# A change to a kernel

A Trainium2 kernel in Tile. Each change is traced through the code before it is run; then its result is given, and at the end why.

## The inputs

From the reference program:

~~~python
D_MODEL = 1024
BATCH = 1
SEQ = 512
DEPTH = 1
D_CONV = 1024
CONV_K = 31
D_RNN = 1280
LRU_HEADS = 16
LRU_BLOCK = D_RNN // LRU_HEADS
LRU_CONV_K = 4
LRU_C = 8.0
D_FF = ((int(math.ceil(8 * D_MODEL / 3)) + 255) // 256) * 256
IN_SPLITS = (2 * D_CONV, D_RNN, D_RNN, D_MODEL, D_MODEL)
D_IN = sum(IN_SPLITS)
EPS = 1e-6
D_FF_2 = 2816
N_MOD = 9
GLA_HEADS = 4
GLA_DK = D_MODEL // 2
GLA_DV = D_MODEL
GLA_HK = GLA_DK // GLA_HEADS
GLA_HV = GLA_DV // GLA_HEADS
GLA_RANK = 16
GLA_TAU = 16.0
GLA_CHUNK = 64
FOX_HEADS = 16
FOX_HD = D_MODEL // FOX_HEADS
FOX_W = FOX_HEADS * FOX_HD
Q_BLOCK = 128
SPLITS = (GLA_DK, GLA_DK, GLA_DV, GLA_RANK, GLA_DV, FOX_W, FOX_W, FOX_W, FOX_HEADS, D_MODEL, D_MODEL)
IN_COLS = 2 * GLA_DK + 2 * GLA_DV + GLA_RANK + 3 * FOX_W + FOX_HEADS + 2 * D_MODEL
_drawn_inputs = setup_inputs
def setup_inputs(seed=0):
    out = dict(first_inputs(seed))
    for name, value in second_inputs(seed + 1).items():
        if name != "x":
            out[name + "_2"] = value
    return out
def setup_inputs(seed=0):
    import zlib
    import numpy as np
    out = dict(_drawn_inputs(seed))
    spreads = {}
    factors = {'norm1_g': 4.742,
     'b_in': 2.683,
     'conv_dw_b': 10.443,
     'conv_ln_g': 28.54,
     'conv_ln_b': 29.64,
     'conv_b_out': 20.989,
     'lru_conv_b': 3.307,
     'lru_ba': 29.467,
     'lru_bx': 25.29,
     'norm2_g': 11.569,
     'norm_f_g': 2.668,
     'g_post_2': 3.064,
     'b_a_2': 4.912,
     'b_f_2': 52.408,
     'g_gla_2': 64.879,
     'w_pb_2': 4.3}
    for name, (base, spread) in spreads.items():
        noise = np.random.default_rng([zlib.crc32(name.encode()), seed]).standard_normal(out[name].shape)
        drawn = base * np.exp(spread * noise) if base else spread * noise
        out[name] = __import__('jax').numpy.asarray(drawn.astype(out[name].dtype))
    for name, factor in factors.items():
        out[name] = (out[name] * factor).astype(out[name].dtype)
    return out
~~~

## The kernel

This version passes the check below. Parts that the changes do not touch are left out, as marked.

~~~python
from collections import deque
from contextlib import ExitStack
import numpy as np
import concourse.bass as bass
import concourse.tile as tile
from concourse import mybir
from concourse.masks import make_identity
F32 = mybir.dt.float32
F32R = mybir.dt.float32r
BF16 = mybir.dt.bfloat16
U8 = mybir.dt.uint8
I32 = mybir.dt.int32
AF = mybir.ActivationFunctionType
ALU = mybir.AluOpType
AX = mybir.AxisListType
P = 128
T = 512
D = 1024
KT = D // P
NFF = 2816 // P
NRNN = 1280 // P
EPS = 1e-6
FULL = (0, T)
HALVES = ((0, T // 2), (T // 2, T))
_COLS = [
# ... lines 26 to 30 left out
COL = {}
# ... lines 32 to 35 left out
NCOL = _n
def lru_rows(m, k):
    return {m: (0, 0, 0), m - 1: (1, 0, 64), m + 1: (1, 64, 0)}[k]
def build(tc, I, O, dbg=None):
    nc = tc.nc
    ctx = ExitStack()
    PS = bass.MemoryType.PSUM
    cp = ctx.enter_context(tc.tile_pool(name="cp", bufs=1))
    wp = ctx.enter_context(tc.tile_pool(name="wp", bufs=1))
    sp = ctx.enter_context(tc.tile_pool(name="sp", bufs=1))
    ap = ctx.enter_context(tc.tile_pool(name="ap", bufs=1))
    pp = ctx.enter_context(tc.tile_pool(name="pp", bufs=1, space=PS))
    NA = 67
    NST, NHI, NLO = 5, 5, 5
    LA_D, LA_P = 4, 4
    NKEEP = {"w_mix_out": 3, "w_out": 3, "ffn_w2": 2}
    uid = [0]
    def nm(s):
        uid[0] += 1
        return f"{s}_{uid[0]}"
    def at(dt=F32, n="a"):
        return ap.tile([P, T], dt, tag="a", bufs=NA, name=nm(n))
    def small(w=4, n="s", dt=F32):
        return sp.tile([P, 8], dt, tag="s", bufs=24, name=nm(n))[:, :w]
    def pmm():
        return pp.tile([P, T], F32, tag="mm", bufs=3, name=nm("mm"))
    def pax():
        return pp.tile([P, T], F32, tag="ax", bufs=5, name=nm("ax"))
    act = nc.scalar.activation
    V = nc.vector
    G = nc.gpsimd
    mm = nc.tensor.matmul
    pcol = cp.tile([P, NCOL], F32, name="pcol")
    nc.gpsimd.dma_start(pcol, I["pcol"])
    def col(name, j=0, w=1):
        c = COL[name] + j
        return pcol[:, c:c + w]
    ident = cp.tile([P, P], F32, name="ident")
    make_identity(nc, ident)
    ones = cp.tile([P, P], F32, name="ones")
    G.memset(ones, 1.0)
    steps = []
    def add(units, fn, own=0.0, frac=1.0):
        us = sum(u[2] * u[3] / P * 0.647 * frac for u in units if u[0] == "w")
        steps.append((units, fn, us - own))
    def wunits(name, m, ktiles, cut):
        out, k = [], 0
        for c in cut:
            out.append(("w", I[name][m][:, k:k + c, :], c, P, (name, m, k)))
            k += c
        assert k == ktiles
        return out
    def split(src, hi, lo, eng=None):
        act(hi, src, AF.Copy)
        (eng or V).tensor_tensor(lo, src, hi, ALU.subtract)
    def mm3(out, whi, wlo, xh, xl, start, stop):
        mm(out, whi, xh, start=start, stop=False)
        mm(out, whi, xl, start=False, stop=False)
        mm(out, wlo, xh, start=False, stop=stop)
    def gemm(out, W, rhs, r=FULL, k0=0, K=None, M=P):
        K = len(rhs) if K is None else K
        k = k0
        for hi, lo, kc in W:
            for c in range(kc):
                h, l = rhs[k]
                mm3(out, hi[c][:, :M], lo[c][:, :M], h[:, r[0]:r[1]], l[:, r[0]:r[1]], k == 0, k == K - 1)
                k += 1
    bg = deque()
    credit = [0.0]
    NEXT = object()
    def later(us, fn):
        bg.append((us, fn))
    def runbg(us):
        credit[0] = min(credit[0] + us, 8.0)
        while bg and (bg[0] is NEXT or credit[0] >= 0.5 * bg[0][0]):
            it = bg.popleft()
            if it is NEXT:
                break
            credit[0] -= it[0]
            it[1]()
        if not bg:
            credit[0] = min(credit[0], 0.0)
    def flush(W=None):
        while bg:
            it = bg.popleft()
            if it is not NEXT:
                it[1]()
        credit[0] = 0.0
    deferred, now = [], [0]
    def defer(n, fn):
        deferred.append((now[0] + n, fn))
    def run_deferred(limit=None):
        due = [d for d in deferred if limit is None or d[0] <= limit]
        deferred[:] = [d for d in deferred if not (limit is None or d[0] <= limit)]
        for _, fn in due:
            fn()
    ones1 = ones[:, 0:1]
    def rstat(pc, accs, r):
        nt = (r[1] - r[0]) // P
        for i, acc in enumerate(accs):
            for j in range(nt):
                mm(pc[:, i * nt + j:i * nt + j + 1], acc[:, r[0] + P * j:r[0] + P * (j + 1)], ones1,
                   start=True, stop=True)
    def rsqrt(a, nt):
        y, t = small(nt), small(nt)
        V.tensor_scalar(t.bitcast(I32), a.bitcast(I32), 1, None, ALU.arith_shift_right)
        V.tensor_scalar(y.bitcast(I32), t.bitcast(I32), -1, 0x5F3759DF, ALU.mult, ALU.add)
        for _ in range(3):
            V.tensor_tensor(t, y, y, ALU.mult)
            V.scalar_tensor_tensor(t, t, -0.5, a, ALU.mult, ALU.mult)
            V.scalar_tensor_tensor(y, t, 1.5, y, ALU.add, ALU.mult)
        return y
    def bcast(y, nt):
        return bcast2(diag(y, nt), nt)
    def diag(y, nt):
        dg = at(n="dg").rearrange("p (n t) -> p n t", t=P)[:, :nt]
        V.tensor_tensor(dg, ident.unsqueeze(1).to_broadcast([P, nt, P]),
                        y.unsqueeze(2).to_broadcast([P, nt, P]), ALU.mult)
        return dg
    def bcast2(dg, nt):
        R = pax()
        mm(R[:, :nt * P], ones, dg.rearrange("p n t -> p (n t)"), start=True, stop=True)
        return R[:, :nt * P]
    def rms_diag(acc, r, scale=1.0 / D):
        nt = (r[1] - r[0]) // P
        pc = pax()
        rstat(pc, [acc], r)
        a = small(nt)
        V.tensor_scalar(a, pc[:, :nt], scale, EPS, ALU.mult, ALU.add)
        return diag(rsqrt(a, nt), nt)
    def rms_rows(acc, r, scale=1.0 / D):
        return bcast2(rms_diag(acc, r, scale), (r[1] - r[0]) // P)
    def sumsq(acc, src, r, first, scale=1.0, eng=None):
        eng = eng or V
        if first:
            act(acc[:, r[0]:r[1]], src, AF.Square, scale=scale)
        else:
            t = at(n="sq")
            act(t[:, r[0]:r[1]], src, AF.Square, scale=scale)
            eng.tensor_tensor(acc[:, r[0]:r[1]], acc[:, r[0]:r[1]], t[:, r[0]:r[1]], ALU.add)
    def pairs(n):
        return [(at(F32R, "hi"), at(F32R, "lo")) for _ in range(n)]
    def rs(t, r):
        return t[:, r[0]:r[1]]
    dcol = {}
    def derive(name, w, fn):
        t = cp.tile([P, w], F32, name="d_" + name)
        fn(t)
        dcol[name] = t
        return t
    def half(src, w):
        return lambda t: V.tensor_scalar(t, col(src, 0, w), 0.5, None, ALU.mult)
# ... lines 188 to 191 left out
    def mk_decay(t):
        lam = col("lru_lambda", 0, 10)
        e, w, w2, s = (cp.tile([P, 10], F32, name=nm("lam")) for _ in range(4))
# ... lines 195 to 211 left out
    mods = cp.tile([P, 72], F32, name="mods")
    crow = cp.tile([P, D], F32, name="crow")
    gp = cp.tile([P, 24], F32, name="gp")
    gq = cp.tile([P, 24], F32, name="gq")
    gfp = cp.tile([P, 8], F32, name="gfp")
# ... lines 217 to 222 left out
        def fn(W):
            w = W[0][:, 0]
            if n == 0:
                ada["c"] = crow
                nc.gpsimd.dma_start(crow, I["c_2"].partition_broadcast(P))
                act(crow, crow, AF.Silu)
            V.scalar_tensor_tensor(w, w, 1.0, crow, ALU.mult, ALU.mult, accum_out=mods[:, n:n + 1])
        add([("raw", I["w_ada"][n], 1, D)], fn, own=1.2)
    X = [at(n=f"x{m}") for m in range(KT)]
    for m in range(KT):
        nc.sync.dma_start(X[m], I["x"][m])
    H = {}
    def start_norm(W):
# ... lines 236 to 238 left out
        R = rms_rows(acc, FULL)
# ... lines 240 to 249 left out
    start_norm(None)
    def delay(acc, u, d, w, b, first=False):
        if d == 0:
            V.tensor_scalar(acc, u, w, b, ALU.mult, ALU.add)
        elif first:
            V.memset(acc[:, 0:d], 0.0)
            V.tensor_scalar(acc[:, d:], u[:, :T - d], w, None, ALU.mult)
        else:
            V.scalar_tensor_tensor(acc[:, d:], u[:, :T - d], w, acc[:, d:], ALU.mult, ALU.add)
    CV = [None] * KT
    def glu_step(m):
        st = {}
        def fa(W):
            pa = pmm()
            gemm(pa, W, H["h"])
            st["a"] = at(n="ga")
            act(st["a"], pa, AF.Identity, bias=col("b_in", m))
# ... lines 267 to 273 left out
            def taps(d0, d1):
                def f():
                    if d0 == 0:
                        cv["p"] = [pax(), pax()]
                    for d in range(d0, d1):
                        w = dcol["hdw"][:, m * 31 + 30 - d:m * 31 + 31 - d]
                        acc = cv["p"][d % 2]
                        delay(acc, u, d, w, col("conv_dw_b", m), first=d < 2)
                return f
            def total():
                CV[m] = at(n="cv")
                act(CV[m], cv["p"][0], AF.Copy)
                V.tensor_tensor(CV[m], CV[m], cv["p"][1], ALU.add)
# ... lines 287 to 292 left out
    def conv_sum(m):
        if m == 1:
            H["cs"] = at(n="lnm")
            G.tensor_tensor(H["cs"], CV[0], CV[1], ALU.add)
        elif m > 1:
            G.tensor_tensor(H["cs"], H["cs"], CV[m], ALU.add)
    XB = [None] * NRNN
    XBP = [None] * NRNN
    XBN = [None] * NRNN
    def rx_step(j):
        def fn(W):
            pz = pmm()
            gemm(pz, W, H["h"])
            z, xb = at(n="rx"), at(n="xb")
            act(z, pz, AF.Identity, bias=col("b_in", 16 + j))
            for d in range(4):
                delay(xb, z, d, col("lru_conv_w", j * 4 + 3 - d), col("lru_conv_b", j))
            XB[j] = xb
            def parts():
                XBP[j] = (at(F32R, "xbh"), at(F32R, "xbl"))
                split(xb, *XBP[j])
            def sides(m):
                XBN[m] = (at(F32R, "xnh"), at(F32R, "xnl"))
                for q in range(2):
                    for k in (m - 1, m + 1):
                        if m // 5 == k // 5:
                            _, to, fr = lru_rows(m % 5, k % 5)
                            nc.sync.dma_start(XBN[m][q][to:to + 64].bitcast(F32),
                                              XBP[k][q][fr:fr + 64].bitcast(F32))
            defer(2, parts)
            for m in (j - 1, j) if j % 5 == 4 else (j - 1,) if j % 5 else ():
                defer(3, lambda m=m: sides(m))
        add(wunits("w_in", 16 + j, KT, [8]), fn, own=2.7)
    GT = {}
# ... lines 327 to 329 left out
        def fn(W):
            (hi, lo, kc), = W
            for q, nmq in ((0, "hba"), (1, "hbx")):
                pg = pmm()
                mm3(pg, hi[2 * q], lo[2 * q], *XBP[j], True, False)
                xh, xl = (t[side] for t in XBN[j])
                mm3(pg, hi[2 * q + 1][side], lo[2 * q + 1][side], xh, xl, False, True)
                th = at(n="gt")
                act(th, pg, AF.Tanh, bias=dcol[nmq][:, j:j + 1], scale=0.5)
                GT[q, j] = th
            r, ith = GT[0, j], GT[1, j]
            tt = at(n="tt")
            act(tt, r, AF.Tanh, bias=pdec[:, j:j + 1], scale=pdec[:, j:j + 1])
            act(r, r, AF.Exp, bias=ndec[:, j:j + 1], scale=ndec[:, j:j + 1])
            a2 = at(n="a2")
            act(a2, r, AF.Square)
            V.scalar_tensor_tensor(tt, a2, 1.0, tt, ALU.add, ALU.mult)
            V.scalar_tensor_tensor(XB[j], ith, 1.0, XB[j], ALU.add, ALU.mult)
            GT[2, j] = tt
        add([("w", I["lru_w"][j], 4, P)], fn, own=1.2)
    def scan_step(g):
        def fn(W):
            for m in range(5):
                j = g * 5 + m
                act(GT[2, j], GT[2, j], AF.Sqrt, scale=0.25)
            for m in range(5):
                j = g * 5 + m
                V.tensor_tensor(XB[j], XB[j], GT[2, j], ALU.mult)
                V.tensor_tensor_scan(XB[j], GT[0, j], XB[j], 0.0, ALU.mult, ALU.add)
        add([], fn, own=6.0)
    HB = [None] * NRNN
    def rg_step(j):
        def fn(W):
            pz = pmm()
            gemm(pz, W, H["h"])
            ge = at(n="ge")
            act(ge, pz, AF.Gelu_apprx_tanh, bias=col("b_in", 26 + j))
            V.tensor_tensor(ge, ge, XB[j], ALU.mult)
            HB[j] = (at(F32R, "hbh"), at(F32R, "hbl"))
            split(ge, *HB[j])
        add(wunits("w_in", 26 + j, KT, [8]), fn, own=1.2)
# ... lines 371 to 376 left out
    YB = [None] * KT
    def yb_step(m):
        st = {}
        def fz(W):
            pz = pmm()
            gemm(pz, W, H["h"])
            th = at(n="thb")
            act(th, pz, AF.Tanh, bias=dcol["hb_in"][:, 44 + m:45 + m], scale=0.5)
            st["th"] = th
        def fy(W):
            py = pmm()
            gemm(py, W, HB)
            V.scalar_tensor_tensor(st["th"], st["th"], 1.0, py, ALU.add, ALU.mult)
            YB[m] = st["th"]
# ... lines 391 to 395 left out
    def ln_mean():
        pc = pax()
        rstat(pc, [H["cs"]], FULL)
        y = small(4)
        V.tensor_scalar(y, pc[:, :4], 1.0 / D, None, ALU.mult)
        H["mean"] = bcast(y, 4)
        H["lnv"] = at(n="lnv")
    def ln_var(m):
        V.tensor_tensor(CV[m], CV[m], H["mean"], ALU.subtract)
        sumsq(H["lnv"], CV[m], FULL, m == 0)
    def ln_rstd():
        H["lnr"] = rms_rows(H["lnv"], FULL)
    def ln_out(m):
        V.tensor_tensor(CV[m], CV[m], H["lnr"], ALU.mult)
        act(CV[m], CV[m], AF.Silu, bias=col("conv_ln_b", m), scale=col("conv_ln_g", m))
        U2.append((at(F32R, "u2h"), at(F32R, "u2l")))
        split(CV[m], *U2[m])
    def ln_push(W):
        later(0.9, ln_mean)
        for m in range(KT):
            later(1.2, lambda m=m: ln_var(m))
        later(3.0, ln_rstd)
        for m in range(KT):
            later(1.2, lambda m=m: ln_out(m))
# ... lines 420 to 424 left out
    def ga_step(m):
        def fn(W):
            pz = pmm()
            gemm(pz, W, H["h"])
            TA[m] = at(n="tha")
            act(TA[m], pz, AF.Tanh, bias=dcol["hb_in"][:, 36 + m:37 + m], scale=0.5)
        add(wunits("w_in", 36 + m, KT, [8]), fn)
    def ya_step(m):
        def fn(W):
            py = pmm()
            gemm(py, W, U2)
            y = at(n="ya")
            act(y, py, AF.Identity, bias=col("conv_b_out", m))
            V.scalar_tensor_tensor(y, TA[m], 1.0, y, ALU.add, ALU.mult)
            V.tensor_tensor(y, y, YB[m], ALU.add)
            hi, lo = at(F32R, "m1h"), at(F32R, "m1l")
            act(hi, y, AF.Copy, scale=0.5)
            V.scalar_tensor_tensor(lo, y, 0.5, hi, ALU.mult, ALU.subtract)
            M1.append((hi, lo))
# ... lines 444 to 452 left out
    def frac(r):
        return (r[1] - r[0]) / T
    def product(name, src, cuts, done, ms, r, own, back=False, between=None):
        st = {}
        K = sum(cuts)
        todo = []
        k0 = 0
# ... lines 460 to 465 left out
        for m, k0, c in todo:
            count[m] += 1
            n = count[m]
            def fn(W, m=m, k0=k0, c=c, n=n):
                if n == 1:
                    st[m] = pmm()
                (hi, lo, _), = W
                for k in range(c):
                    h, l = src[k0 + k]
                    mm3(rs(st[m], r), hi[k], lo[k], rs(h, r), rs(l, r), n == 1 and k == 0,
                        n == len(cuts) and k == c - 1)
                if n == len(cuts):
                    done(rs(st[m], r), m, r)
# ... lines 479 to 497 left out
    def acc_sumsq(key, src, m, r, scale=1.0):
        if key not in H:
            H[key] = at(n="acc")
            H[key, "seen"] = set()
        seen = H[key, "seen"]
        first = all(t not in seen for t in range(r[0], r[1], T // 2))
        seen.update(range(r[0], r[1], T // 2))
        sumsq(H[key], src, r, first, scale=scale)
    def mix_done(ps, m, r):
        V.tensor_tensor(rs(X[m], r), rs(X[m], r), ps, ALU.add)
        acc_sumsq("acc", rs(X[m], r), m, r)
    def normed(r, R, pre):
        def grp(m0):
            def f():
                ts = []
                for m in range(m0, m0 + 4):
                    t = at(n="ht")
                    pre(m, rs(t, r), R[0])
                    ts.append(t)
                for m in range(m0, m0 + 4):
                    post_split(m, rs(ts[m - m0], r), r)
            return f
        return [(3.3, grp(0)), (3.3, grp(4))]
    SH = [None]
    def post_split(m, t, r):
        h, l = H["h"][m]
        h, l = rs(h, r), rs(l, r)
        if SH[0] is None:
            split(t, h, l)
        else:
            sh = SH[0](m)
            act(h, t, AF.Identity, bias=sh)
            V.scalar_tensor_tensor(l, t, sh, h, ALU.add, ALU.subtract)
    def n2_half(r):
        R = [None]
        def f0():
            if r[0] == 0:
                H["h"] = M1
            R[0] = rms_rows(H["acc"], r)
        def pre(m, t, R):
            V.scalar_tensor_tensor(t, rs(X[m], r), col("norm2_g", m), R, ALU.mult, ALU.mult)
        def end():
            if r[1] == T:
                del H["acc"]
                SH[0] = lambda m: mods[:, m:m + 1]
        return [(1.3, f0)] + normed(r, R, pre) + [(0.0, end)]
    CUT22 = [8, 7, 7]
    NH = 6
    NF = 4
    def ffn_pair(u, PF, j, r, back=False, between=None):
        st = {}
        def fin():
            s = rs(st["s"], r)
            V.tensor_tensor(s, s, rs(st["u"], r), ALU.mult)
            if j >= len(PF):
                PF.append((at(F32R, "pfh"), at(F32R, "pfl")))
            h, l = PF[j]
            split(s, rs(h, r), rs(l, r))
        def fg(W):
            pg = pmm()
            gemm(rs(pg, r), W, H["h"], r)
            st["s"] = at(n="fs")
            act(rs(st["s"], r), rs(pg, r), AF.Silu)
            if back:
                fin()
        def fu(W):
            st["u"] = pmm()
            gemm(rs(st["u"], r), W, H["h"], r)
            if not back:
                fin()
        ug, uu = u(j)
        two = [(ug, fg), (uu, fu)]
        for i, (w, f) in enumerate(two[::-1] if back else two):
            add([w], f, frac=frac(r), own=1.2 * frac(r) if i else 0.0)
            if between:
                between()
    def ffn_first(u, PF):
        def f(r):
            for j in range(NH):
                ffn_pair(u, PF, j, r) if r[0] == 0 else ffn_pair(u, PF, NH - 1 - j, r, True)
        return f
    def ffn_rest(u, PF, between=None):
        ffn_first(u, PF)(HALVES[1])
        for j in range(NH, NFF):
            ffn_pair(u, PF, j, FULL, between=between)
    PF1, PF2, PF3 = [], [], []
    u1 = lambda j: wunits("ffn_w1", j, KT, [8]) + wunits("ffn_w3", j, KT, [8])
    u2 = lambda j: wunits("w_gu1", j, KT, [8]) + wunits("w_gu1", NFF + j, KT, [8])
    u3 = lambda j: wunits("w_gu2", j, KT, [8]) + wunits("w_gu2", NFF + j, KT, [8])
    boundary("w_mix_out", M1, [8], mix_done, 0, n2_half, ffn_first(u1, PF1))
    def ada_between():
        H["ada"] = H.get("ada", 0.0) + 1.75
        while H["ada"] >= 1.0:
            H["ada"] -= 1.0
            ada_step()
    ffn_rest(u1, PF1, ada_between)
    def mods_done(W):
        V.tensor_tensor(mods, mods, col("b_ada_2", 0, 72), ALU.add)
        for i in range(3):
            c = slice(8 * i, 8 * i + 8)
            V.scalar_tensor_tensor(gp[:, c], mods[:, 24 * i + 8:24 * i + 16], 1.0, col("g_pre_2", 8 * i, 8),
                                   ALU.add, ALU.mult)
            V.scalar_tensor_tensor(gq[:, c], mods[:, 24 * i + 16:24 * i + 24], 0.5 if i != 1 else 1.0,
                                   col("g_post_2", 8 * i, 8), ALU.mult, ALU.mult)
        V.tensor_tensor(gfp, gp[:, 0:8], col("norm_f_g", 0, 8), ALU.mult)
    def ffn1_done(ps, m, r):
        V.tensor_tensor(rs(X[m], r), rs(X[m], r), ps, ALU.add)
        acc_sumsq("acc", rs(X[m], r), m, r)
        acc_sumsq("acc2", rs(X[m], r), m, r, scale=col("norm_f_g", m))
    def nf_half(r):
        R, R1 = [None], [None]
# ... lines 609 to 624 left out
        def pre(m, t, R):
            V.scalar_tensor_tensor(t, rs(X[m], r), gfp[:, m:m + 1], R, ALU.mult, ALU.mult)
        def xs():
            for m in range(KT):
                V.scalar_tensor_tensor(rs(X[m], r), rs(X[m], r), col("norm_f_g", m), R1[0], ALU.mult, ALU.mult)
            if r[1] == T:
                del H["acc"], H["acc2"]
        return [(2.5, f0)] + normed(r, R, pre) + [(3.2, xs)]
    def ada_rest():
        ada_step()
        if ada["n"] == 72 and "end" not in ada:
            ada["end"] = True
            add([], mods_done)
    boundary("ffn_w2", PF1, CUT22, ffn1_done, NF, nf_half, ffn_first(u2, PF2), ada_rest)
    assert "end" in ada
    def y_done(i, ps, m, r):
        if "Y" not in H:
            H["Y"] = [None] * KT
        if H["Y"][m] is None:
            H["Y"][m] = at(n="y")
        act(rs(H["Y"][m], r), ps, AF.Copy, scale=gq[:, 8 * i + m:8 * i + m + 1])
        acc_sumsq("accy", ps, m, r)
    def post_half(i, src, last=False):
        def epi(r):
            Y = H["Y"]
            Ry, R = [None], [None]
            nt = (r[1] - r[0]) // P
            def f0():
                Ry[0] = rms_diag(H["accy"], r)
            def upd(m0):
                def f():
                    for m in range(m0, m0 + 2):
                        y, x = rs(Y[m], r), rs(X[m], r)
                        V.tensor_tensor(y, y, Ry[0], ALU.mult)
                        V.tensor_tensor(x, x, y, ALU.add)
                        if last:
                            nc.sync.dma_start(O["out"][m][:, r[0]:r[1]], x)
                        else:
                            acc_sumsq("accx", x, m, r)
                return f
            def f2():
                if r[0] == 0:
                    H["h"] = src[:KT]
                    SH[0] = lambda m: mods[:, 24 * (i + 1) + m:24 * (i + 1) + m + 1]
                R[0] = rms_diag(H["accx"], r)
            def f1():
                Ry[0] = bcast2(Ry[0], nt)
            def f3():
                R[0] = bcast2(R[0], nt)
            def pre(m, t, R):
                V.scalar_tensor_tensor(t, rs(X[m], r), gp[:, 8 * (i + 1) + m:8 * (i + 1) + m + 1], R,
                                       ALU.mult, ALU.mult)
            def end():
                if r[1] == T:
                    del H["accy"], H["Y"]
                    H.pop("accx", None)
# ... lines 681 to 686 left out
    HK, HV, HD = 128, 256, 64
    reset = cp.tile([P, T], U8, name="reset")
# ... lines 689 to 691 left out
    LEVELS = [64, 32, 16, 8, 4, 2, 1]
    lmask = cp.tile([P, 7, P], U8, name="lmask")
    maskb = cp.tile([P, P], BF16, name="maskb")
    identb = cp.tile([P, P], BF16, name="identb")
    def mk_masks(W):
        V.tensor_copy(identb, ident)
        t = at(n="mk")
        G.memset(t[:, :P], 0.0)
        G.affine_select(t[:, :P], t[:, :P], pattern=[[-1, P]], compare_op=ALU.is_ge, fill=-1e38, base=0,
                        channel_multiplier=1)
        V.tensor_copy(maskb, t[:, :P])
        for l, m in enumerate(LEVELS[1:]):
            q = at(n="mk")[:, :P]
            G.memset(q, 1.0)
            n = P // (2 * m)
            qv = q.rearrange("p (b c) -> p b c", c=2 * m)
            G.affine_select(qv, qv, pattern=[[-2 * m, n], [0, 2 * m]], compare_op=ALU.is_ge, fill=0.0, base=0,
                            channel_multiplier=1)
            G.affine_select(qv, qv, pattern=[[2 * m, n], [0, 2 * m]], compare_op=ALU.is_ge, fill=0.0, base=m - 1,
                            channel_multiplier=-1)
            G.affine_select(qv, qv, pattern=[[0, n], [1, 2 * m]], compare_op=ALU.is_ge, fill=0.0, base=-m,
                            channel_multiplier=0)
            V.tensor_copy(lmask[:, l], q)
        V.tensor_copy(lmask[:, 6], ident)
    add([], mk_masks)
    Q, K_, LA, S = [None] * 4, [None] * 4, [None] * 4, {}
    VA, VB, OA, OAP, RW = [[], []], [[], []], [], [], {}
    QH, KH, PR, PTT, OB = {}, {}, {}, {}, [None] * KT
    def small_half(r):
        def fn(W):
            ps = pmm()
            gemm(ps[0:48, r[0]:r[1]], W, H["h"], r, M=48)
            if "al" not in S:
                S["al"], S["fz"] = at(n="al"), at(n="fz")
            act(S["al"][0:16, r[0]:r[1]], ps[0:16, r[0]:r[1]], AF.Copy)
            act(S["fz"][32:48, r[0]:r[1]], ps[32:48, r[0]:r[1]], AF.Identity, bias=col("b_f_2")[32:48])
        add([("w", I["w2sm"], 8, 48, "w2sm")], fn, frac=frac(r) * 2.6)
    def fox_row(h):
        for t, F in zip(KH[h], S["F"]):
            G.dma_start(t[HD:HD + 1], F[32 + h:33 + h])
    def fox_qk(h2, isq, r=FULL, row=True):
        def fn(W):
            ps = pmm()
            gemm(rs(ps, r), W, H["h"], r)
            for e in range(2):
                h = 2 * h2 + e
                L = QH if isq else KH
                if h not in L:
                    L[h] = (at(F32R, "qh" if isq else "kh"), at(F32R, "ql" if isq else "kl"))
                    if isq:
                        G.memset(L[h][0][HD:HD + 1].bitcast(F32), 1.0)
                hi, lo = (t[0:HD, r[0]:r[1]] for t in L[h])
                pe = ps[e * HD:(e + 1) * HD, r[0]:r[1]]
                if isq:
                    act(hi, pe, AF.Copy, scale=HD ** -0.5)
                    V.scalar_tensor_tensor(lo, pe, HD ** -0.5, hi, ALU.mult, ALU.subtract)
                else:
                    split(pe, hi, lo)
                if not isq and row:
                    fox_row(h)
        add(wunits("w2fm", (16 if isq else 24) + h2, KT, [8]), fn, frac=frac(r), own=1.2 * frac(r))
    NPRE, NQA = 1, 3
    def mix_first(r):
        todo = [lambda: small_half(r)]
        for j in range(NQA):
            for isq in (True, False):
                todo.append(lambda j=j, isq=isq: qa_step(j, isq, r))
        for j in range(NPRE):
            for isq in (True, False):
                todo.append(lambda j=j, isq=isq: fox_qk(j, isq, r, False))
        for f in todo if r[0] == 0 else todo[::-1]:
            f()
    def qa_step(j, isq, r=FULL):
        def fn(W):
            ps = pmm()
            gemm(rs(ps, r), W, H["h"], r)
            L = Q if isq else K_
            if L[j] is None:
                L[j] = at(n="qk")
            act(rs(L[j], r), rs(ps, r), AF.Copy, scale=HK ** -0.5 if isq else 1.0)
        add(wunits("w2fm", j if isq else 4 + j, KT, [8]), fn, frac=frac(r))
    boundary("w_dn1", PF2, CUT22, lambda *a: y_done(0, *a), NF, post_half(0, PF2), mix_first)
    mix_first(HALVES[1])
    xd = ctx.enter_context(tc.tile_pool(name="xd", bufs=1, space=bass.MemoryType.DRAM)).tile([KT, P, T], F32, name="xd")
    def x_out(W):
        for m in range(KT):
            nc.sync.dma_start(xd[m], X[m])
            X[m] = None
    def x_in(W):
        for m in range(KT):
            X[m] = at(n="x")
            nc.sync.dma_start(X[m], xd[m])
    add([], x_out)
    def logsig(zs, sl):
        es = [at(n="ls") for _ in zs]
        for z, e in zip(zs, es):
            act(e[sl], z[sl], AF.Abs)
        for e in es:
            act(e[sl], e[sl], AF.Exp, scale=-1.0)
        for e in es:
            act(e[sl], e[sl], AF.Ln, bias=1.0)
        for z, e in zip(zs, es):
            V.scalar_tensor_tensor(z[sl], z[sl], 0.0, e[sl], ALU.min, ALU.subtract)
    def forget(W):
        fz = S.pop("fz")
        q = slice(32, 48)
        logsig([fz], q)
        F = at(n="F")
        V.tensor_tensor_scan(F[q], ones[q, 0:1].to_broadcast([16, T]), fz[q], 0.0, ALU.mult, ALU.add)
        V.tensor_scalar(F[q], F[q], -1.0, None, ALU.mult)
        S["F"] = at(F32R, "Fh"), at(F32R, "Fl")
        split(F[q], S["F"][0][q], S["F"][1][q])
        for h in range(2 * NPRE):
            fox_row(h)
    def decays(W):
        al = S.pop("al")
        w_a2 = at(n="w_a2")[0:16]
        nc.gpsimd.dma_start(w_a2, I["w_a2"])
        for j in range(4):
            ps = pax()
            mm(ps, w_a2[:, j * P:(j + 1) * P], al[0:16], start=True, stop=True)
            z = at(n="la")
            act(z, ps, AF.Identity, bias=col("b_a_2", j))
            LA[j] = z
        logsig(LA, slice(0, P))
        for j in range(4):
            V.tensor_tensor_scan(LA[j], reset, LA[j], 0.0, ALU.mult, ALU.add)
    add([], forget)
    VST = {}
    def v_steps(g, dst, k0=0, k1=4):
        st = VST.setdefault(g, {})
        for kp in range(k0, k1):
            def fn(W, kp=kp):
                if kp == 0:
                    st["ps"] = [pax() for _ in range(4)]
                (hi, lo, kc), = W
                for c in range(2):
                    k = 2 * kp + c
                    h, l = H["h"][k]
                    for t in range(4):
                        sl = slice(t * P, (t + 1) * P)
                        o = st["ps"][t]
                        mm(o, h[:, sl], hi[c], start=k == 0, stop=False)
                        mm(o, l[:, sl], hi[c], start=False, stop=False)
                        mm(o, h[:, sl], lo[c], start=False, stop=k == 7)
                if kp == 3:
                    for t in range(4):
                        dst.append((at(F32R, "vh"), at(F32R, "vl")))
                        split(st["ps"][t], *dst[t])
            add([("w", I["w2v"][g, kp], 2, T)], fn, own=2.4 if kp == 3 else 0.0)
    def r_step(j):
        def fn(W):
            ps = pmm()
            gemm(ps, W, H["h"])
            w = at(n="rw")
            act(w, ps, AF.Tanh, scale=0.5)
            V.scalar_tensor_tensor(w, w, 1.0, ps, ALU.add, ALU.mult)
            RW[j] = w
        add(wunits("w2fm", 8 + j, KT, [8]), fn, own=0.6)
    ITAU = 1.0 / 16.0
    def gla_level(h, l):
        def f():
            m = LEVELS[l]
            b, q, k = LA[h], Q[h], K_[h]
            n = T // (2 * m)
            v = lambda t: t.rearrange("p (n c) -> p n c", c=2 * m)
            if l == 0:
                S["A", h] = at(n="A")
                G.memset(S["A", h], 0.0)
            E = at(n="E")
            bv, ev = v(b), v(E)
            ref = bv[:, :, m - 1:m].to_broadcast([P, n, m])
            V.tensor_tensor(ev[:, :, :m], ref, bv[:, :, :m], ALU.subtract)
            V.tensor_tensor(ev[:, :, m:], bv[:, :, m:], ref, ALU.subtract)
            act(E, E, AF.Exp, scale=ITAU)
            V.tensor_tensor(ev[:, :, :m], ev[:, :, :m], v(k)[:, :, :m], ALU.mult)
            V.tensor_tensor(ev[:, :, m:], ev[:, :, m:], v(q)[:, :, m:], ALU.mult)
            S["E", h, l] = E
        return f
    def gla_join(h, l):
        def f():
            m = LEVELS[l]
            E = S.pop(("E", h, l))
            ps = pax()
            for j in range(4):
                sl = slice(j * P, (j + 1) * P)
                mm(ps[:, sl], E[:, sl], E[:, sl], start=True, stop=True)
            A3, p3 = (t.rearrange("p (n t) -> p n t", t=P) for t in (S["A", h], ps))
            if m == 64:
                V.tensor_copy(A3[0:64, :, 64:], p3[0:64, :, 64:])
            else:
                V.copy_predicated(A3, lmask[:, l - 1].unsqueeze(1).to_broadcast([P, 4, P]), p3)
        return f
    def gla_diag(h):
        def f():
            ps = pax()
            for j in range(4):
                sl = slice(j * P, (j + 1) * P)
                mm(ps[:, sl], K_[h][:, sl], Q[h][:, sl], start=True, stop=True)
            A3, p3 = (t.rearrange("p (n t) -> p n t", t=P) for t in (S["A", h], ps))
            V.copy_predicated(A3, lmask[:, 6].unsqueeze(1).to_broadcast([P, 4, P]), p3)
        return f
    def gla_off(h):
        def f():
            b, q, k = LA[h], Q[h], K_[h]
            blk = lambda t, j, n=1: t[:, j * P:(j + n) * P]
            tot = small(4)
            V.tensor_scalar(tot, b.rearrange("p (n t) -> p n t", t=P)[:, :, P - 1], ITAU, None, ALU.mult)
            et = small(4)
            act(et, tot, AF.Exp)
            eq, ek = at(n="eq"), at(n="ek")
            act(blk(eq, 1, 2), blk(b, 1, 2), AF.Exp, scale=ITAU)
            act(blk(eq, 0), blk(b, 3), AF.Exp, scale=ITAU)
            V.tensor_tensor(blk(eq, 1, 2), blk(eq, 1, 2), blk(q, 1, 2), ALU.mult)
            V.tensor_tensor(blk(eq, 0), blk(eq, 0), blk(q, 3), ALU.mult)
            V.tensor_scalar(blk(eq, 3), blk(eq, 0), et[:, 2:3], None, ALU.mult)
            for j in range(3):
                act(blk(ek, j), blk(b, j), AF.Exp, scale=-ITAU, bias=tot[:, j:j + 1])
            V.tensor_tensor(blk(ek, 0, 3), blk(ek, 0, 3), blk(k, 0, 3), ALU.mult)
            V.tensor_scalar(blk(ek, 3), blk(ek, 0), et[:, 1:2], None, ALU.mult)
            p0, p1 = pax(), pax()
            mm(p0[:, 0:P], blk(ek, 0), blk(eq, 1), start=True, stop=True)
            mm(p0[:, P:3 * P], blk(ek, 3), blk(eq, 2, 2), start=True, stop=True)
            mm(p1[:, 0:2 * P], blk(ek, 1), blk(eq, 2, 2), start=True, stop=True)
            mm(p1[:, 2 * P:3 * P], blk(ek, 2), blk(eq, 0), start=True, stop=True)
            A = S.pop(("A", h))
            hl = [(at(F32R, "Ah"), at(F32R, "Al")) for _ in range(3)]
            dst = [(0, 0), (1, 0), (2, 0), (2, 2)]
            for j, (i, o) in enumerate(dst):
                split(blk(A, j), blk(hl[i][0], o), blk(hl[i][1], o))
            for i, o, n, src in ((0, 1, 3, p0[:, 0:3 * P]), (1, 1, 2, p1[:, 0:2 * P]), (2, 1, 1, p1[:, 2 * P:3 * P])):
                split(src, blk(hl[i][0], o, n), blk(hl[i][1], o, n))
            S["AT", h] = [tuple(blk(hl[i][q], o, 4 - j) for q in (0, 1)) for j, (i, o) in enumerate(dst)]
        return f
    def gla_out(h):
        def f():
            AT = S.pop(("AT", h))
            acc = at(n="acc")
            os = []
            for i in range(2):
                ps = pax()
                c = slice((h % 2) * HV + i * P, (h % 2) * HV + (i + 1) * P)
                for j in range(4):
                    vh, vl = VA[h // 2][j]
                    mm3(ps[:, j * P:], vh[:, c], vl[:, c], *AT[j], j == 0, j == 3)
                o = at(n="oa")
                act(o, ps, AF.Copy)
                sumsq(acc, ps, FULL, i == 0)
                os.append(o)
            S["o", h] = os, rms_diag(acc, FULL, 1.0 / HV)
        return f
    def gla_norm(h):
        def f():
            os, dg = S.pop(("o", h))
            R = bcast2(dg, 4)
            for i, o in enumerate(os):
                j = 2 * h + i
                V.scalar_tensor_tensor(o, o, col("g_gla_2", j), R, ALU.mult, ALU.mult)
                V.scalar_tensor_tensor(o, o, 0.5, RW.pop(j), ALU.mult, ALU.mult)
                OA.append(o)
        return f
    def oa_split(W):
        while OA:
            OAP.append((at(F32R, "oah"), at(F32R, "oal")))
            split(OA.pop(0), *OAP[-1])
    def push(fs):
        add([], lambda W: bg.extend(fs))
    def gla(h):
        out = []
        for l in range(8):
            if l < 7:
                out.append((1.6, gla_level(h, l)))
            if l > 0:
                out += [NEXT, (0.5, gla_join(h, l - 1))] if l == 7 else [(0.5, gla_join(h, l - 1))]
        return out + [(0.6, gla_diag(h)), (3.2, gla_off(h)), NEXT, (1.4, gla_out(h)), NEXT, (2.6, gla_norm(h))]
    def fox_scores(h):
        q, k = QH.pop(h), KH.pop(h)
        mx, sm = small(4), small(4)
        Pt = [at(n="p") for _ in range(3)]
        dst = [Pt[2][:, 3 * P:], Pt[1][:, 0:2 * P], Pt[2][:, 0:3 * P], Pt[0]]
        for i in (3, 2, 1, 0):
            n = (i + 1) * P
            ps = pax()
            c = slice(i * P, (i + 1) * P)
            mm(ps[:, :n], q[0][0:HD + 1, c], k[0][0:HD + 1, :n], start=True, stop=False)
            mm(ps[:, :n], q[0][0:HD + 1, c], k[1][0:HD + 1, :n], start=False, stop=False)
            mm(ps[:, :n], q[1][0:HD, c], k[0][0:HD, :n], start=False, stop=False)
            mm(ps[:, i * P:n], identb, maskb, start=False, stop=True)
            V.tensor_reduce(mx[:, i:i + 1], ps[:, :n], axis=AX.X, op=ALU.max, negate=True)
            act(dst[i], ps[:, :n], AF.Exp, bias=mx[:, i:i + 1], accum_out=sm[:, i:i + 1])
        V.reciprocal(sm, sm)
        for i in (3, 2, 1, 0):
            V.tensor_scalar(dst[i], dst[i], sm[:, i:i + 1], None, ALU.mult)
        PR[h] = dst
    def fox_trans(h):
        src = PR.pop(h)
        out = []
        hl = [(at(F32R, "pth"), at(F32R, "ptl")) for _ in range(3)]
        for b, js in enumerate(((0,), (1,), (2, 3))):
            ps = pax()
            o = 0
            for j in js:
                out.append((b, o, 4 - j))
                for i in range(j, 4):
                    nc.tensor.transpose(ps[:, o * P:(o + 1) * P], src[i][:, j * P:(j + 1) * P], ident)
                    o += 1
            split(ps[:, :o * P], hl[b][0][:, :o * P], hl[b][1][:, :o * P])
        PTT[h] = [tuple(hl[b][q][:, o * P:(o + n) * P] for q in (0, 1)) for b, o, n in out]
    def fox_out(h):
        pt = PTT.pop(h)
        ps = pax()
        c = slice((h % 8) // 2 * P, (h % 8) // 2 * P + P)
        for j in range(4):
            vh, vl = VB[h // 8][j]
            mm3(ps[:, j * P:], vh[:, c], vl[:, c], *pt[j], j == 0, j == 3)
        if OB[h // 2] is None:
            OB[h // 2] = (at(F32R, "obh"), at(F32R, "obl"))
        q = slice((h % 2) * HD, (h % 2) * HD + HD)
        hi, lo = OB[h // 2]
        split(ps[q], hi[q], lo[q])
    def slot(n):
        def fn(W):
            if n < 16:
                fox_scores(n)
            if 0 <= n - 2 < 16:
                fox_out(n - 2)
            if 0 <= n - 1 < 16:
                fox_trans(n - 1)
        add([], fn, own=5.0 if n < 16 else 2.0)
    TG, T2, MG = [None] * KT, [None] * KT, []
    def gate(wj, m):
        def fn(W):
            ps = pmm()
            gemm(ps, W, H["h"])
            TG[m] = at(n="mg")
            act(TG[m], ps, AF.Tanh, scale=0.5)
        add(wunits("w2fm", wj, KT, [8]), fn)
    def val_b(m):
        def fn(W):
            ps = pmm()
            gemm(ps, W, OB)
            V.scalar_tensor_tensor(TG[m], TG[m], 1.0, ps, ALU.add, ALU.mult)
            T2[m] = TG[m]
        add(wunits("w_pb", m, KT, [8]), fn, own=0.6)
    def val_a(m):
        def fn(W):
            ps = pmm()
            gemm(ps, W, OAP)
            y = TG[m]
            V.scalar_tensor_tensor(y, y, 1.0, ps, ALU.add, ALU.mult)
            V.tensor_tensor(y, y, T2[m], ALU.add)
            hi, lo = at(F32R, "mh"), at(F32R, "ml")
            act(hi, y, AF.Copy, scale=0.5)
            V.scalar_tensor_tensor(lo, y, 0.5, hi, ALU.mult, ALU.subtract)
            MG.append((hi, lo))
        add(wunits("w_pa", m, KT, [8]), fn, own=1.8)
    def side_b(m):
        gate(40 + m, m)
        val_b(m)
    v_steps(2, VB[0])
    fill = []
    for j in range(NPRE, KT):
        fill += [lambda j=j: fox_qk(j, True), lambda j=j: fox_qk(j, False)]
    fill.insert(9, lambda: v_steps(3, VB[1]))
    fill += [lambda: r_step(0), lambda: r_step(1)]
    for n in range(16):
        fill.pop(0)()
        if n == 16:
            add([], decays)
        slot(n)
    add([], decays)
    for f in fill:
        f()
    v_steps(0, VA[0], 0, 2)
    slot(16)
    v_steps(0, VA[0], 2, 4)
    slot(17)
    r_step(2)
    r_step(3)
    push(gla(0) + gla(1))
    for m in range(4):
        side_b(m)
    v_steps(1, VA[1])
    for j in range(NQA, 4):
        qa_step(j, True)
        qa_step(j, False)
    for j in range(4, 8):
        r_step(j)
# ... lines 1080 to 1090 left out
    for m in range(KT):
        val_a(m)
    boundary("w_out", MG, [8], lambda *a: y_done(1, *a), 0, post_half(1, MG), ffn_first(u3, PF3))
    ffn_rest(u3, PF3)
    boundary("w_dn2", PF3, CUT22, lambda *a: y_done(2, *a), NF, post_half(2, PF3, last=True))
    flat, of_step, kept = [], [], set()
    for units, _, _ in steps:
# ... lines 1098 to 1110 left out
    last = {}
    for i, ids in enumerate(of_step):
        for n in ids:
            last[n] = i
# ... lines 1115 to 1117 left out
    def dma_to(n):
        while pos["d"] < min(n, len(flat)):
            kind, src, kc, w = flat[pos["d"]][0][:4]
            st = wp.tile([P, 8 * P], F32, tag="st", bufs=NST, name=nm("st"))
            st = st[:, :kc * w].rearrange("p (k c) -> p k c", c=w)
            nc.sync.dma_start(st, src)
            staged[pos["d"]] = st
            pos["d"] += 1
    def prep_one(step):
# ... lines 1127 to 1129 left out
        st = staged.pop(n)
        if kind == "raw":
            ready[n] = st
        else:
            his, los = [], []
            if n in kept:
                for c in range(0, kc, T // w):
                    e = min(kc, c + T // w)
                    hi, lo = (at(F32R, t)[:, :(e - c) * w].rearrange("p (k c) -> p k c", c=w) for t in ("khi", "klo"))
                    split(st[:, c:e], hi, lo)
                    his += [hi[:, k] for k in range(e - c)]
                    los += [lo[:, k] for k in range(e - c)]
            else:
                hi = wp.tile([P, 8 * P], F32R, tag="whi", bufs=NHI, name=nm("whi"))
                lo = wp.tile([P, 8 * P], F32R, tag="wlo", bufs=NLO, name=nm("wlo"))
                hi, lo = (t[:, :kc * w].rearrange("p (k c) -> p k c", c=w) for t in (hi, lo))
                split(st, hi, lo, G if n in on_pool else None)
                his += [hi[:, k] for k in range(kc)]
                los += [lo[:, k] for k in range(kc)]
            ready[n] = (his, los, kc)
            spent[0] += kc * w / P * 0.143
        pos["p"] += 1
    def live(step):
        return sum(1 for n, v in ready.items() if isinstance(v, tuple) and n not in kept and last[n] >= step)
    on_pool = set()
    for i, ids in enumerate(of_step):
        if pool_steps[0] <= i < pool_steps[1]:
            on_pool.update(n for n in ids if n % 3 != 2)
    top = 0
    for i, (units, fn, slack) in enumerate(steps):
        ids = of_step[i]
        top = max([top] + [n + 1 for n in ids])
# ... lines 1162 to 1180 left out
def pack(inputs):
    f = {k: np.asarray(v) for k, v in inputs.items()}
    A = {}
    def cols(v):
        v = np.asarray(v).reshape(-1, P)
        return v.T
# ... lines 1187 to 1202 left out
    def blocks(w):
        k, m = w.shape
        return np.ascontiguousarray(w.reshape(k // P, P, m // P, P).transpose(2, 1, 0, 3))
    for dst, src in (("w_in", "w_in"), ("conv_w_out", "conv_w_out"), ("lru_w_out", "lru_w_out"),
                     ("w_mix_out", "w_mix_out"), ("ffn_w1", "ffn_w1"), ("ffn_w3", "ffn_w3"), ("ffn_w2", "ffn_w2"),
                     ("w_gu1", "w_gu1_2"), ("w_dn1", "w_dn1_2"), ("w_gu2", "w_gu2_2"), ("w_dn2", "w_dn2_2"),
                     ("w_pa", "w_pa_2"), ("w_pb", "w_pb_2"), ("w_out", "w_out_2")):
        A[dst] = blocks(f[src][0])
    w2 = f["w_in_2"][0]
    seg = lambda a, n: w2[:, a:a + n]
    A["w2fm"] = blocks(np.concatenate([seg(0, 512), seg(512, 512), seg(2064, 1024), seg(3088, 1024), seg(4112, 1024),
                                       seg(6176, 1024), seg(7200, 1024)], axis=1))
# ... lines 1215 to 1222 left out
    for g in range(2):
        for q, name in enumerate(("lru_wa", "lru_wx")):
            for h in range(8):
                blk, h0, h1 = f[name][0, g * 8 + h], h * 80, h * 80 + 80
# ... lines 1227 to 1236 left out
def kernel(**inputs):
    import concourse.bacc as bacc
    from concourse.bass_utils import run_bass_kernel_spmd
    arrays = pack(inputs)
    nc = bacc.Bacc("TRN2", target_bir_lowering=False, num_devices=1)
    I = {n: nc.dram_tensor(n, a.shape, mybir.dt.from_np(a.dtype), kind="ExternalInput").ap()
         for n, a in arrays.items()}
    out = nc.dram_tensor("out", (KT, P, T), F32, kind="ExternalOutput").ap()
# ... lines 1245 to 1250 left out
~~~

## The check

Each version is built for the chip and then run in the instruction-level simulator with its race detector on. The run must end, and the outputs must be finite and agree with the reference within bounds. A version can fail by a data race, a semaphore race, a deadlock, NaN or inf, wrong values, a read of memory that it has not written, or a refusal by the build. The simulator fills memory that was never written with NaN and refuses most reads of bytes that still belong to an earlier tile. Tile gives a tile its slot at its first write; tiles of one tag take their slots in the order in which the code first writes them, while other ready work may be reordered; a deadlock over slots is found when the kernel is built.

## Change 1, to the kernel above

~~~diff
--- before.py
+++ after.py
@@ -727,8 +727,8 @@
             act(S["fz"][32:48, r[0]:r[1]], ps[32:48, r[0]:r[1]], AF.Identity, bias=col("b_f_2")[32:48])
         add([("w", I["w2sm"], 8, 48, "w2sm")], fn, frac=frac(r) * 2.6)
     def fox_row(h):
-        for t, F in zip(KH[h], S["F"]):
-            G.dma_start(t[HD:HD + 1], F[32 + h:33 + h])
+        for i, F in enumerate(S["F"]):
+            G.dma_start(KH[h][0][HD + i:HD + i + 1], F[32 + h:33 + h])
     def fox_qk(h2, isq, r=FULL, row=True):
         def fn(W):
             ps = pmm()
@@ -737,10 +737,13 @@
                 h = 2 * h2 + e
                 L = QH if isq else KH
                 if h not in L:
-                    L[h] = (at(F32R, "qh" if isq else "kh"), at(F32R, "ql" if isq else "kl"))
+                    L[h] = (at(F32R, "qa" if isq else "ka"), at(F32R, "qb" if isq else "kb"))
                     if isq:
-                        G.memset(L[h][0][HD:HD + 1].bitcast(F32), 1.0)
-                hi, lo = (t[0:HD, r[0]:r[1]] for t in L[h])
+                        G.memset(L[h][0][HD:HD + 2].bitcast(F32), 1.0)
+                a, b = (rs(t, r) for t in L[h])
+                hi, lo = a[0:HD], b[HD:] if isq else b[0:HD]
+                copy = b[0:HD] if isq else b[HD:]
+                G.dma_start(copy.bitcast(F32), hi.bitcast(F32))
                 pe = ps[e * HD:(e + 1) * HD, r[0]:r[1]]
                 if isq:
                     act(hi, pe, AF.Copy, scale=HD ** -0.5)
@@ -973,9 +976,8 @@
             n = (i + 1) * P
             ps = pax()
             c = slice(i * P, (i + 1) * P)
-            mm(ps[:, :n], q[0][0:HD + 1, c], k[0][0:HD + 1, :n], start=True, stop=False)
-            mm(ps[:, :n], q[0][0:HD + 1, c], k[1][0:HD + 1, :n], start=False, stop=False)
-            mm(ps[:, :n], q[1][0:HD, c], k[0][0:HD, :n], start=False, stop=False)
+            mm(ps[:, :n], q[0][0:HD + 2, c], k[0][0:HD + 2, :n], start=True, stop=False)
+            mm(ps[:, :n], q[1][:, c], k[1][:, :n], start=False, stop=False)
             mm(ps[:, i * P:n], identb, maskb, start=False, stop=True)
             V.tensor_reduce(mx[:, i:i + 1], ps[:, :n], axis=AX.X, op=ALU.max, negate=True)
             act(dst[i], ps[:, :n], AF.Exp, bias=mx[:, i:i + 1], accum_out=sm[:, i:i + 1])
~~~

### Trace

1. Hunks in order.
- `fox_row`: both forget rows now go into tile `KH[h][0]`, partitions 64 and 65, instead of partition 64 of each of the two tiles.
- `fox_qk`: tile names change, and the tag stays "a" with `bufs=NA`. The memset of ones covers partitions 64:66 of `QH[h][0]`. `hi` is `a[0:HD]`. `lo` is `b[HD:]` for q and `b[0:HD]` for k. A new `G.dma_start` copies `hi` into the other half of `b`, SBUF to SBUF.
- `fox_scores`: three score matmuls become two, with contraction depths 66 and 128, into the same `pax()` tile. The mask matmul is unchanged.

2. Intended arithmetic. Tile q[0] holds qhi on 0:64 and ones on 64:66. Tile k[0] holds khi on 0:64, Fh on 64 and Fl on 65. The first matmul gives qhi·khi + Fh + Fl. Tile q[1] is meant as [copy of qhi; qlo] and k[1] as [klo; copy of khi], which gives qhi·klo + qlo·khi. The old sum was qhi·khi + Fh, plus qhi·klo + Fl, plus qlo·khi. The terms match, provided the copies hold the finished `hi`.

3. Parsing of `hi, lo = a[0:HD], b[HD:] if isq else b[0:HD]`. The conditional binds tighter than the comma, so `hi` is always `a[0:HD]`. `b[HD:]` is 64:128, 64 partitions, the same count as `pe`. Shapes agree on both sides of the copy: [64, 256] for a half and [64, 512] for FULL.

4. Who writes `hi` before the new DMA reads it? The order in the code is:
`G.dma_start(copy.bitcast(F32), hi.bitcast(F32))`
`pe = ps[e * HD:(e + 1) * HD, r[0]:r[1]]`
`act(hi, pe, AF.Copy, scale=HD ** -0.5)` for q, or `split(pe, hi, lo)` for k, whose first line is `act(hi, src, AF.Copy)`.
The DMA is traced before the write of `hi`. Tile derives dependencies from the traced order. The DMA is therefore a read with no earlier writer on those bytes, and the activation becomes a write after that read, made to follow it. The copy takes the bytes as they stood before the activation on every schedule.

5. First trip by hand. `mix_first` with r = (0, 256) lists `small_half`, six `qa_step` calls, then `fox_qk(0, True, r, False)` and `fox_qk(0, False, r, False)`. The lines of `boundary` that call it are partly left out; `mix_first(HALVES[1])` is printed and reverses the list.
- q, e = 0, h = 0: the tiles are new, and the memset writes partitions 64:66 of `a` over all 512 columns. That first write gives `a` its slot. The DMA then reads partitions 0:64, columns 0:256 of `a`. Nothing under this name has written them.
- q, e = 1, h = 1: the same, with fresh tiles.
- k, h = 0 and 1: there is no memset and `row` is False. The DMA is the very first access to `a`, and it is a read.

6. What do those bytes hold? The tag "a" has 67 slots of 2 KiB per partition. Before this step the kernel has created far more than 67 such tiles: 8 for X, 8 CV, 10 XB, 20 XBP, 20 XBN, 30 gate tiles, 20 HB and 44 for each PF list. The tag has been through its slots several times. Most of those tiles are written over all 128 partitions, so partitions 0:64 of the slot very probably belong to an earlier tile. The simulator refuses such a read. If the bytes had never been written, the first event would still be a read of unwritten memory.

7. Second half and later trips. With r = (256, 512), `h in L` holds and no tile is created. The DMA reads columns 256:512 of partitions 0:64, while the first half wrote only columns 0:256. The read is unwritten again. In the middle trip j = 4 (heads 8, 9) and the last, j = 7 (heads 14, 15), r is FULL and the tiles are fresh, so the whole [64, 512] read precedes its write. `fox_row` comes after `split` and touches only partitions 64 and 65. No trip has the write first.

8. Could the build stop earlier? In the k case a tile is read before it has any write, and a slot is given at the first write. The Trainium skill does not say what the builder does with that. The q case comes first in step order and has a slot from its memset, so it is well formed for allocation. A refusal at build on the k tile stays possible but cannot be shown from the printed lines.

9. Legality of the new DMA. Both sides are bitcast to F32, so no cast takes place. It is issued from GpSimd, both ends are SBUF, and partitions come from dim 0. Per the Trainium skill page "PSUM — Partial Sum Buffer", DMA cannot reach PSUM; here it touches only `a` and `b`. Its neighbours on the GpSimd queue are the memset on partitions 64:66 and the `fox_row` DMAs, all on disjoint bytes from the copy.

10. `fox_row`. The destination `KH[h][0][65:66]` starts at partition 65. It is a DMA operand of one partition, F32R on both sides. `F[32 + h:33 + h]` runs from 32 to 47 and is written by `split(F[q], ...)` over 32:48. For heads 0 and 1 `forget` calls it after that split. For later heads the call comes from steps added after `add([], forget)`. Rows 64 and 65 are covered over 512 columns before `fox_scores` reads them.

11. `lo` placement. For q with e = 0, `V.scalar_tensor_tensor(lo, pe, HD ** -0.5, hi, ...)` reads PSUM 0:64 and SBUF 0:64 and writes partitions 64:128. Only one input is in SBUF and one in PSUM. The Trainium skill page "VectorE: DVE Perf Modes" ties the hang and the NCC_IBIR297 refusal to SBUF inputs that start apart, and a single SBUF input cannot meet that. The output starts at quadrant boundary 64.

12. Matmuls. Both operands of the first start at partition 0 with 66 rows, and both of the second have 128 rows. The output is `ps[:, :n]` with n at most 512, one bank. `start=True` is on the first only, so the second and the mask matmul accumulate on set bits. The removed third matmul carried waits on q[1] and k[0], and the two remaining ones read those tiles themselves. The tile count is still two per head in each of `QH` and `KH`, so slot pressure on "a" does not grow.

13. Weighing. The arithmetic, `fox_row`, the `lo` placement and the matmuls close. The copy does not: it reads `hi` before `act` writes it, for every head and on every schedule. The first instance is head 0 of q, partitions 0:64 of a recycled slot. NaN or wrong scores would come only later, in `q[1]·k[1]`. A build refusal over the unwritten k tile is possible but unsupported by the printed lines. The forecast is a failure on the DMA's read of bytes that this tile has not written.

Verdict before the run: it reads memory that it has not written, or goes out of bounds (chance of passing: 2 in 100).

### Result

The version read memory that it had not written, or went out of bounds.

~~~text
RuntimeError: Attempt to read data for sbuf tensor qa_1764_11056 (id: 1499) accessed memory that's potentially conflicting with
  - pfl_1468_9006 (line 57, 
~~~

## Trying a fix

Steps 4 to 6 found it: tile qa_1764_11056 is `QH[h][0]`, whose `hi` the new `G.dma_start` reads before `act`; pfl_1468_9006, an earlier `PF` low half, still owns those bytes. Line 57 belongs to pfl; there the message is cut. The copy must follow both branches.

~~~diff
--- before.py
+++ after.py
@@ -744,5 +744,4 @@
                 hi, lo = a[0:HD], b[HD:] if isq else b[0:HD]
                 copy = b[0:HD] if isq else b[HD:]
-                G.dma_start(copy.bitcast(F32), hi.bitcast(F32))
                 pe = ps[e * HD:(e + 1) * HD, r[0]:r[1]]
                 if isq:
@@ -751,4 +750,5 @@
                 else:
                     split(pe, hi, lo)
+                G.dma_start(copy.bitcast(F32), hi.bitcast(F32))
                 if not isq and row:
                     fox_row(h)
~~~

Both branches now write `hi` before the copy, for halves and FULL alike, so `q[1]` and `k[1]` hold 128 written rows when `fox_scores` reads them. Tile counts stay at two per head in each of `QH` and `KH`. The added DMA now waits on `act` in the GpSimd queue, which could expose a semaphore race or an ordering deadlock; `fox_row` already waits there similarly, so passing is likely. Chance of passing: 86 in 100.

The patched version passed the check.

The run confirms that the copy after both branches passes; the patched version was not run on a chip. The patch cures the fault: the DMA now has the write of `hi` to wait for, and nothing of the change is given up. The wait it adds is the one that the copied data needs. The GpSimd-queue deadlock and semaphore race feared in the forecast did not appear. The printed code shows no other place to mend.

## Why change 1 failed

Tile takes dependencies from the order of the code, so a read coded before its producer gets no wait on it. Before the change, `hi` was read only after the `act` that writes it, by the subtraction for `lo` and by the score matmuls.

A chip would be harmed too (not run): by the code's order the copy would carry stale bytes into `q[1]` and `k[1]`, and the second score matmul would use them.

The trace in hindsight. Step 4 decided the case, and it holds. Step 6 held the bytes "very probably" an earlier tile's; the message confirms it. Step 8's doubt is settled for this run: the build accepted the k tile read before any write, and the simulator stopped on a "qa" tile. Step 13 names head 0 as first; the message gives no head, and the call for the first half rests on left-out lines of `boundary`. Step 6's counts for CV, XB, XBP, XBN, the gate tiles and HB rest on left-out loop calls. Its "44 for each PF list" is false for `PF3`, which is filled only from `boundary("w_out", ...)` on, after the `fox_qk` steps; the step's conclusion stands without it. The patched version passed with the new `fox_row`, the `lo` placement and the two score matmuls kept, as steps 10 to 12 expected; the trace named no second fault and the run showed none.

To carry over. When a change adds a read of a freshly computed slice in Tile, such as a copy, check that the read stands after the instruction that writes that slice in code order. A memset on other partitions gives the tile a slot but does not write the bytes that the copy reads.
